# A change to a kernel

A Trainium2 kernel in raw Bass. Each change is traced through the code before it is run; then its result is given, and at the end why.

## The inputs

From the reference program:

~~~python
D_MODEL = 1024
BATCH = 1
SEQ = 256
DEPTH = 2
GRID_W = 64
CTX_LEN = 256
ROPE_THETA = 10000.0
NORM_EPS = 1e-6
SUBLN_EPS = 1e-5
LN_EPS = 1e-5
Q_BLOCK = 128
A_GROUPS = 8
A_WIDTH = D_MODEL // 2
A_GROUP_DIM = A_WIDTH // A_GROUPS
A_CHUNK = 128
B_HEADS = 4
B_HEAD_DIM = 64
B_V_DIM = 2 * B_HEAD_DIM
B_WIDTH = B_HEADS * B_V_DIM
B_QK = B_HEADS * 2 * B_HEAD_DIM
EVEN_IN = 3 * A_WIDTH + 2 * B_QK + 2 * B_WIDTH
EVEN_MIX = A_WIDTH + B_WIDTH
EVEN_SPLITS = (A_WIDTH, 2 * A_WIDTH, 3 * A_WIDTH, 3 * A_WIDTH + B_QK,
               3 * A_WIDTH + 2 * B_QK, 3 * A_WIDTH + 2 * B_QK + B_WIDTH)
C_HEADS = 8
C_NOPE = 128
C_ROPE = 64
C_V = 128
C_Q_RANK = 256
C_KV_RANK = 128
C_WIDTH = C_HEADS * C_V
ODD_IN = C_Q_RANK + C_KV_RANK + C_ROPE + C_WIDTH
ODD_SPLITS = (C_Q_RANK, C_Q_RANK + C_KV_RANK, C_Q_RANK + C_KV_RANK + C_ROPE)
N_EVEN = (DEPTH + 1) // 2
N_ODD = DEPTH // 2
F32 = jnp.float32
GLA_HEADS = 4
GLA_VW = D_MODEL // 2
GLA_DV = GLA_VW // GLA_HEADS
GLA_LORA = 16
def setup_inputs(seed=0):
    out = dict(first_inputs(seed))
    for name, value in second_inputs(seed + 1).items():
        if name != "x":
            out[name + "_2"] = value
    return out
def setup_inputs(seed=0):
    import zlib
    import numpy as np
    out = dict(_drawn_inputs(seed))
    spreads = {}
    factors = {'norm_w': 4.775,
     'ada_b': 3.534,
     'a_bs': 7.172,
     'a_ln_w': 7.886,
     'a_ln_b': 8.0,
     'b_lq1': 4.838,
     'b_lk1': 2.781,
     'b_lq2': 200.0,
     'b_lk2': 4.395,
     'b_subln_w': 6.906,
     'c_q_norm_w': 8.0,
     'c_kv_norm_w': 8.0,
     'gla_a_b_2': 4.827,
     'gla_norm_g_2': 4.761,
     'rwkv_w2_2': 8.0,
     'rwkv_a0_2': 3.099,
     'rwkv_k_k_2': 3.323,
     'rwkv_lnx_g_2': 2.803,
     'rwkv_lnx_b_2': 4.949}
    for name, (base, spread) in spreads.items():
        noise = np.random.default_rng([zlib.crc32(name.encode()), seed]).standard_normal(out[name].shape)
        drawn = base * np.exp(spread * noise) if base else spread * noise
        out[name] = __import__('jax').numpy.asarray(drawn.astype(out[name].dtype))
    for name, factor in factors.items():
        out[name] = (out[name] * factor).astype(out[name].dtype)
    return out
~~~

## The kernel

This version passes the check below. Parts that the changes do not touch are left out, as marked.

~~~python
import math
from contextlib import ExitStack, contextmanager
import numpy as np
import concourse.bass as bass
from concourse import mybir
F32 = mybir.dt.float32
F32R = mybir.dt.float32r
BF16 = mybir.dt.bfloat16
U32 = mybir.dt.uint32
ALU = mybir.AluOpType
ACT = mybir.ActivationFunctionType
AX_X = mybir.AxisListType.X
P = 128
D = 1024
KC = D // P
T = 256
TC = 512
SLOT = 2048
SLOTS = 4
WB = SLOT // KC
# ... lines 21 to 23 left out
BANKS = 8
A_W, A_G = 512, 8
B_H, B_D, B_V = 4, 64, 128
C_H, C_N, C_R, C_V, C_Q, C_KV = 8, 128, 64, 128, 256, 128
G_H, G_K, G_V, G_LORA, G_TAU = 4, 64, 128, 16, 16.0
R_H, R_N = 8, 64
CH = 64
# ... lines 31 to 36 left out
def axial_tables():
    t = np.arange(T)
    half = B_D // 2
# ... lines 40 to 49 left out
def constants():
    i = np.arange(P)
    tiles = lambda a: np.concatenate([a[:P], a[P:]], -1)
# ... lines 53 to 62 left out
    parts["axcos"], parts["axsin"] = tiles(ca), tiles(sa)
# ... lines 64 to 108 left out
NROWS = _o
class Steps:
    def __init__(self, sem):
        self.sem, self.n = sem, 0
    def step(self, ins):
        ins.then_inc(self.sem, 1)
        self.n += 1
        return self.n
    def settle(self, eng, n=None):
        eng.wait_ge(self.sem, self.n if n is None else n)
def spread(ap, axis, n):
    a = ap.unsqueeze(axis)
    shape = list(a.shape)
    shape[axis] = n
    return a.broadcast_to(shape)
class Core:
    def __init__(self, nc, ctx, dram):
# ... lines 126 to 130 left out
        self.bank = [ctx.enter_context(nc.psum_tensor(f"bank{b}", [P, BANK], F32)) for b in range(BANKS)]
        self.landed = [self.sem(f"weights_landed{s}") for s in range(SLOTS)]
        self.filled = self.sem("bank_filled")
        self.drained = {"act": self.sem("act_drained"), "dve": self.sem("dve_drained")}
# ... lines 135 to 140 left out
        self.ndrained = {"act": 0, "dve": 0}
# ... lines 142 to 150 left out
    def sb(self, name, shape, dt=F32):
        self.made[name] = self.made.get(name, 0) + 1
        if self.made[name] > 1:
            name = f"{name}_{self.made[name]}"
        return self.ctx.enter_context(self.nc.sbuf_tensor(name, shape, dt))
    @contextmanager
    def room(self):
        outer = self.ctx
        with ExitStack() as self.ctx:
            yield
        self.ctx = outer
    def sem(self, name):
        return self.whole.enter_context(self.nc.semaphore(name))
    def col(self, name, i=0, n=1):
        o = COL_AT[name][0] + i
        return self.cols[:, o:o + n] if o < COLS2 else self.cols1[:, o - COLS2:o - COLS2 + n]
    def feed(self, sync, count):
# ... lines 168 to 178 left out
    def ask_root(self, dve, x, scale, eps):
        dve.tensor_scalar(x, x, scale, eps, ALU.mult, ALU.add).then_inc(self.radicand, 1)
        self.asked += 1
        dve.wait_ge(self.rooted, self.asked)
        self.dve.step(dve.reciprocal(x, x))
        self.dve.settle(dve)
    def root(self, act, x):
        self.answered += 1
        act.wait_ge(self.radicand, self.answered)
        act.activation(x, x, ACT.Sqrt).then_inc(self.rooted, 1)
    def begin(self):
        self.taken_before = self.taken
# ... lines 191 to 197 left out
class Fills:
    def __init__(self, k, owners):
        self.k, self.owners = k, owners
        self.base = k.nfilled
        self.dbase = dict(k.ndrained)
# ... lines 203 to 207 left out
        k.ndrained.update(seen)
    def bank(self, n):
        return self.k.bank[n % BANKS]
    def wait_free(self, pe, n):
        if n >= BANKS:
            owner, count = self.count[n - BANKS]
            pe.wait_ge(self.k.drained[owner], count)
    def wait_drained(self, eng, n):
        owner, count = self.count[n]
        eng.wait_ge(self.k.drained[owner], count)
    def fill(self, ins):
        ins.then_inc(self.k.filled, 1)
# ... lines 220 to 222 left out
    def drain(self, n, ins):
        ins.then_inc(self.k.drained[self.owners[n]], 1)
class Split:
    def __init__(self, k, widths, ahead=False):
        self.k, self.widths = k, widths
# ... lines 228 to 249 left out
    def low(self, eng, h):
# ... lines 251 to 255 left out
        eng.tensor_tensor(k.lo[g % PARTS][:, 0:n], src, k.hi[g % PARTS][:, 0:n].bitcast(F32), ALU.subtract).then_inc(k.lo_ready, 1)
    def parts(self, pe, h):
        k, g, w = self.k, self.h0 + h, self.widths[h // PARTS]
# ... lines 259 to 263 left out
        mm.then_inc(self.k.consumed, 1)
    def wait_done(self, eng, h):
        eng.wait_ge(self.k.consumed, self.h0 + h + 1)
class Ahead:
    def __init__(self, k):
        self.split = Split(k, [k.plan[k.taken][1] // KC], ahead=True)
        k.split_ahead = PARTS
    def high(self, act):
        for h in range(PARTS):
            self.split.high(act, h)
# ... lines 274 to 280 stand in the diff
    with nc.Block() as block:
        k.begin()
        split = Split(k, widths)
        counts, seen = [], dict(k.ndrained)
        for b in range(n):
# ... lines 286 to 293 stand in the diff
                norm.tensor(pe)
            for b in range(n):
# ... lines 296 to 301 stand in the diff
                        norm.wait_chunk(pe, KC // PARTS * (part + 1) - 1)
                    for i, (kind, arg) in enumerate(outs(b)):
                        bank = k.bank[4 * (b % 2) + i]
                        groups = [(0, widths[b])] if kind == "token" else arg
                        for j, (f0, f1) in enumerate(groups):
                            for c in range(KC // PARTS):
                                cc = KC // PARTS * part + c
                                for q, (wp, xp) in enumerate(((0, 0), (0, 1), (1, 0))):
                                    if kind == "token":
                                        out, lhs, rhs = bank[:, 0:f1], x[xp][:, cc, arg * P:arg * P + P], w[wp][:, c, :]
                                    else:
                                        out, lhs, rhs = bank[0:f1 - f0, j * tokens:(j + 1) * tokens], w[wp][:, c, f0:f1], x[xp][:, cc, 0:tokens]
                                    mm = pe.matmul(out, lhs, rhs, start=(j == 0 and cc == 0 and q == 0),
                                                   stop=(cc == KC - 1 and q == 2), skip_group_check=True)
                    split.done(mm)
        def program(name, eng):
            act, low = name == "act", name == low_on
            if norm and act:
                norm.squares(eng)
            for b in range(-1, n):
                for h in range(PARTS * (b + 1), PARTS * (b + 2)):
                    if h < PARTS * n and act:
                        split.high(eng, h)
                    if h < PARTS * n and low:
                        split.low(eng, h)
                if norm and b == -1 and name != "pool":
                    (norm.scalar if act else norm.vector)(eng)
                if b >= 0 and name != "pool":
                    for i in range(len(outs(b))):
# ... lines 331 to 336 stand in the diff
        @block.vector
        def _(dve):
            program("dve", dve)
        @block.gpsimd
        def _(pool):
            program("pool", pool)
        @block.sync
        def _(sync):
            for dst, src in loads:
                sync.dma_start(dst, src).then_inc(loaded, 16)
            k.feed(sync, n)
            if loads:
                sync.wait_ge(loaded, 16 * len(loads))
def copy(kind, eng, dst, src, func=ACT.Copy):
# ... lines 351 to 353 left out
def plan_columns(k, w, c0, c1):
    for c in range(c0, c1, WB):
        n = min(WB, c1 - c)
        k.plan.append((w.rearrange("(k p) n -> p k n", p=P)[:, :, c:c + n], KC * n))
def setup(k):
    nc, d = k.nc, k.d
    k.h = k.sb("residual", [P, KC, TC])
    k.ones = k.sb("ones", [P, P])
    k.cols1 = k.sb("cols1", [P, NCOLS - COLS2])
    loaded = k.sem("setup_loaded")
    with nc.Block() as block:
        k.begin()
        @block.sync
        def _(sync):
            sync.dma_start(k.cols[:, :], d["cols"][:, 0:COLS2]).then_inc(loaded, 16)
            sync.dma_start(k.cols1[:, :], d["cols"][:, COLS2:NCOLS]).then_inc(loaded, 16)
            k.feed(sync, 0)
        @block.scalar
        def _(act):
            o = CONST_AT["ident"][0]
            act.dma_start(k.ident[:, :], d["const"][:, o:o + P]).then_inc(loaded, 16)
            o = CONST_AT["ones"][0]
            act.dma_start(k.ones[:, :], d["const"][:, o:o + P]).then_inc(loaded, 16)
            act.dma_start(k.h[:, :, 0:T], d["xT"].rearrange("(k p) t -> p k t", p=P)).then_inc(loaded, 16)
            act.dma_start(k.h[:, :, T:TC], d["ctxT"].rearrange("(k p) t -> p k t", p=P)).then_inc(loaded, 16)
            act.wait_ge(loaded, 96)
def modulation(k):
# ... lines 381 to 383 left out
    with k.room():
# ... lines 385 to 387 left out
        ready, turned = k.sem("cond_ready"), k.sem("mod_turned")
        with nc.Block() as block:
# ... lines 390 to 392 left out
            def _(act):
                k.act.step(act.activation(cond[:, :, :].rearrange("p k c -> p (k c)"), k.col("cond", 0, 16), ACT.Silu))
                k.act.settle(act)
                act.activation(parts[:, :, 0:2], cond[:, :, :], ACT.Copy).then_inc(ready, 1)
                for h in range(PARTS * n):
                    split.high(act, h)
            @block.tensor
            def _(pe):
                pe.wait_ge(ready, 2)
                for b in range(n):
                    if b >= BANKS:
                        pe.wait_ge(k.drained["dve"], k.ndrained["dve"] + b - BANKS + 1)
                    for part in range(PARTS):
                        hi, lo = split.parts(pe, PARTS * b + part)
                        for c in range(KC // PARTS):
                            cc = KC // PARTS * part + c
                            pe.matmul(k.bank[b % BANKS][0:4, 0:WB], parts[:, cc, :], hi[:, c, :], start=(cc == 0), stop=False,
                                      skip_group_check=True)
# ... lines 411 to 413 left out
                for layer in range(2):
                    pe.wait_ge(k.drained["dve"], k.ndrained["dve"] + 12 * (layer + 1))
# ... lines 416 to 420 left out
            def _(dve):
                S = k.dve
                dve.wait_ge(ready, 1)
                dve.tensor_tensor(parts[:, :, 2:4], cond[:, :, :], parts[:, :, 0:2].bitcast(F32), ALU.subtract).then_inc(ready, 1)
                for b in range(n + 1):
# ... lines 426 to 428 left out
                    if b >= 1:
                        split.wait_done(dve, PARTS * b - 1)
                        dve.tensor_copy(rowed[:, b - 1, :], k.bank[(b - 1) % BANKS][0:4, 0:WB]).then_inc(k.drained["dve"], 1)
# ... lines 432 to 443 left out
            def _(sync):
                k.feed(sync, n)
        k.ndrained["dve"] += n
class RmsNorm:
    def __init__(self, k, layer, tokens, out, work):
        self.k, self.layer, self.tokens, self.out, self.work = k, layer, tokens, out, work
        self.squared, self.summed, self.scaled, self.rounded, self.ready = (
            k.sem(f"{s}_{layer}") for s in ("squared", "summed", "scaled", "rounded", "normed"))
        self.rstd = k.sb("rms_rstd", [P, tokens])
# ... lines 453 to 455 left out
    def tensor(self, pe):
        k = self.k
        for c in range(KC):
            pe.wait_ge(self.squared, c + 1)
            mm = pe.matmul(k.bank[7][:, 0:self.tokens], k.ones[:, :], self.work[:, c, 0:self.tokens], start=(c == 0), stop=(c == KC - 1))
        mm.then_inc(self.summed, 1)
    def scalar(self, act):
        k = self.k
        k.root(act, self.rstd[:, :])
        for c in range(KC):
# ... lines 466 to 475 left out
            act.activation(self.out[0][:, c, 0:self.tokens], x, ACT.Copy).then_inc(self.rounded, 1)
    def vector(self, dve):
# ... lines 478 to 483 left out
        for c in range(KC + 2):
            if c < KC:
                dve.tensor_tensor(self.work[:, c, 0:n], k.h[:, c, 0:n], self.rstd[:, :], ALU.mult).then_inc(self.scaled, 1)
            if c >= 2:
                dve.wait_ge(self.rounded, c - 1)
                dve.tensor_tensor(lo[:, c - 2, 0:n], self.work[:, c - 2, 0:n], hi[:, c - 2, 0:n].bitcast(F32), ALU.subtract).then_inc(self.ready, 1)
    def wait_chunk(self, pe, c):
        pe.wait_ge(self.ready, c + 1)
# ... lines 492 to 496 left out
        def _(pe):
            norm.tensor(pe)
        @block.gpsimd
        def _(pool):
            ahead.low(pool)
        @block.scalar
        def _(act):
            norm.squares(act)
            ahead.high(act)
            norm.scalar(act)
        @block.vector
        def _(dve):
            norm.vector(dve)
        @block.sync
        def _(sync):
            k.feed(sync, 0)
def project_out(k, src, tokens, update, name):
    per = 2 if tokens == T else 1
    outs = [("feature", [(0, P), (P, 2 * P)])] if per == 2 else [("feature", [(0, P)]), ("feature", [(P, 2 * P)])]
    project(k, src, tokens, [WB] * (D // WB), lambda b: outs,
            lambda kind, eng, b, i, bank: update(eng, 2 * b + i, bank), lambda b, i: "dve")
def to_feature_major(k, jobs, name, project_next=False):
# ... lines 519 to 521 left out
    with nc.Block() as block:
# ... lines 523 to 530 left out
        def _(pe):
            for n, (sources, _) in enumerate(jobs):
                fills.wait_free(pe, n)
                for j, s in enumerate(sources):
                    w = s.shape[1]
                    mm = pe.transpose(fills.bank(n)[0:w, j * P:j * P + P], s, k.ident[:, :])
                fills.fill(mm)
# ... lines 538 to 548 left out
        def _(dve):
            for n in range(0 if pairs else 1, len(jobs), 1 if pairs else 2):
                fills.wait_full(dve, n)
                if pairs:
                    dve.wait_ge(highs, n + 1)
                    fills.drain(n, dve.tensor_tensor(jobs[n][1][1], views(n), jobs[n][1][0].bitcast(F32), ALU.subtract))
# ... lines 555 to 557 left out
        def _(pool):
            if ahead:
                ahead.low(pool)
        @block.sync
        def _(sync):
            k.feed(sync, 0)
def rope_axial(eng, k, x, cos, sin, heads, tmp, S=None):
    S = S or k.pool
    xv = x.rearrange("p (h s e d) -> p (h s) e d", h=heads, s=2, e=2)
    tv = tmp.rearrange("p (h s e d) -> p (h s) e d", h=heads, s=2, e=2)
    x4 = x.rearrange("p (h s e d) -> p h s e d", h=heads, s=2, e=2)
    t4 = tmp.rearrange("p (h s e d) -> p h s e d", h=heads, s=2, e=2)
    s4 = sin.rearrange("p (s e d) -> p s e d", s=2, e=2)
    for s in range(2):
        for e in range(2):
            S.step(eng.tensor_tensor(t4[:, :, s, e, :], x4[:, :, s, 1 - e, :], spread(s4[:, s, e, :], 1, heads), ALU.mult))
    S.settle(eng)
    x3, t3 = x.rearrange("p (h d) -> p h d", h=heads), tmp.rearrange("p (h d) -> p h d", h=heads)
# ... lines 576 to 673 stand in the diff
    n_units = len(units)
    prob = k.sb("prob", [P, 3, 2, TC])
    pT = k.sb("pT", [P, 2, TC])
    mx = k.sb("mx", [P, 3, 2])
    sums = k.sb("sums", [P, 3, 2])
    ss = k.sb("ss", [P, len(units)])
    junk = k.sb("junk", [P, B_V])
    scored, maxed, exped = k.sem("scored"), k.sem("maxed"), k.sem("exped")
    combined, turned, turned_out = k.sem("combined"), k.sem("turned"), k.sem("turned_out")
    mixed, squared, finished = k.sem("attended"), k.sem("out_squared"), k.sem("finished")
    keys = lambda m: (0, TC) if m < 2 else (T, TC)
    with nc.Block() as block:
        k.begin()
        @block.tensor
        def _(pe):
# ... lines 689 to 706 left out
            def attend(u):
# ... lines 708 to 716 left out
                mm.then_inc(mixed, 1)
# ... lines 718 to 725 left out
        def _(act):
            for u in range(n_units + 4):
# ... lines 728 to 736 left out
                if 2 <= u <= n_units + 1:
# ... lines 738 to 740 left out
                    if w >= 2:
                        act.wait_ge(mixed, w - 1)
                    act.activation(pT[:, w % 2, 0:b - a], k.bank[4 * (w % 2) + 2][:, 0:b - a], ACT.Copy).then_inc(turned_out, 1)
                if u >= 4:
                    w = u - 4
                    act.wait_ge(mixed, w + 1)
# ... lines 747 to 754 left out
        def _(dve):
            S = k.dve
            def maxes(u):
# ... lines 758 to 764 left out
                dve.tensor_scalar(mx[:, u % 3, :], mx[:, u % 3, :], -(B_D ** -0.5), None, ALU.mult).then_inc(maxed, 1)
            def combine(u):
# ... lines 767 to 774 left out
                dve.scalar_tensor_tensor(out=p0, in0=p1, scalar=s[:, 1:2], in1=p0, op0=ALU.mult, op1=ALU.add).then_inc(combined, 1)
            def finish(u):
# ... lines 777 to 779 left out
                dve.tensor_tensor(out, k.bank[4 * (u % 2) + 3][:, 0:B_V], row("subln_w"), ALU.mult).then_inc(finished, 1)
# ... lines 781 to 796 left out
        def _(sync):
            k.feed(sync, 0)
def attention(k, units, n_keys, scores_of, value_of, scale, bias_of, store, name):
# ... lines 800 to 807 left out
    normed, turned, turned_out = k.sem(f"normed_{name}"), k.sem(f"turned_{name}"), k.sem(f"turned_out_{name}")
    mixed, stored = k.sem(f"attended_{name}"), k.sem(f"stored_{name}")
# ... lines 810 to 884 left out
        def _(pool):
            ahead.low(pool)
        @block.sync
        def _(sync):
            k.feed(sync, 0)
def odd_project(k, xn, cq, ckv, zT, norm):
    def outs(b):
# ... lines 892 to 894 left out
    def store(name, eng, b, i, bank):
# ... lines 896 to 900 left out
def latent_norms(k, cq, ckv, row, const):
    nc = k.nc
    tmp = k.sb("odd_tmp", [P, C_Q])
# ... lines 904 to 932 left out
        def _(act):
            k.root(act, ss[:, 0:2])
            k.root(act, ss[:, 2:6])
        @block.sync
        def _(sync):
            k.feed(sync, 0)
def odd_queries(k, cqT, ckvT, qnT, qr, knT, v):
    nc = k.nc
    with nc.Block() as block:
# ... lines 942 to 947 left out
        def piece(n):
# ... lines 949 to 957 left out
            m, half = divmod(i, 2)
            return v[:, m, 512 * half:512 * half + 512], bank[:, :]
        @block.tensor
        def _(pe):
            for n, (kind, g, i) in enumerate(jobs):
# ... lines 963 to 981 left out
                else:
                    m, half = divmod(i, 2)
# ... lines 984 to 988 left out
        def _(act):
            for n in range(0, len(jobs), 2):
                dst, src = piece(n)
                fills.wait_full(act, n)
                fills.drain(n, act.activation(dst, src, ACT.Copy))
        @block.vector
        def _(dve):
            for n in range(1, len(jobs), 2):
                dst, src = piece(n)
                fills.wait_full(dve, n)
                fills.drain(n, dve.tensor_copy(dst, src))
        @block.sync
        def _(sync):
            k.feed(sync, 3)
def rotate_queries(k, qr, const):
    nc = k.nc
    tmp = k.sb("qrope_tmp", [P, 2, C_H * C_R])
    with nc.Block() as block:
# ... lines 1007 to 1011 left out
        def _(pool):
            rotate(pool, k.pool, 0)
        @block.vector
        def _(dve):
            rotate(dve, k.dve, 1)
        @block.sync
        def _(sync):
            k.feed(sync, 0)
def load(k, name, pairs):
    nc = k.nc
    loaded = k.sem(f"loaded_{name}")
    with nc.Block() as block:
        k.begin()
        @block.sync
        def _(sync):
            k.feed(sync, 0)
        @block.scalar
        def _(act):
            for dst, src in pairs:
                act.dma_start(dst, src).then_inc(loaded, 16)
            act.wait_ge(loaded, 16 * len(pairs))
def first_block(k):
    nc, d = k.nc, k.d
    h = k.h
    def residual(layer):
        def update(dve, n, bank):
            for s in range(2):
                c, o, which = (n, h[:, n, s * T:s * T + T], s) if layer == 0 else (n + s, h[:, n + s, 0:T], 0)
                ins = dve.scalar_tensor_tensor(out=o, in0=bank[:, s * T:s * T + T], scalar=k.mod[:, layer, 16 + c, which:which + 1],
                                               in1=o, op0=ALU.mult, op1=ALU.add)
                if s == 0:
                    k.dve.step(ins)
            return ins
        return update
    with k.room():
        rows = k.sb("rows", [P, NROWS])
        consts = k.sb("consts", [P, 2 * 128])
        wsT = k.sb("wsT", [P, A_G, P])
# ... lines 1050 to 1057 stand in the diff
            mix = k.sb("mix", [P, 4, D])
            with k.room():
                proj = k.sb("proj", [P, 4, 7 * A_W])
# ... lines 1061 to 1069 stand in the diff
                for c0, dst in ((3 * A_W, qT), (4 * A_W, kT)):
                    for m in range(4):
                        jobs.append(([proj[:, m, c0 + P * f:c0 + P * f + P] for f in range(4)], dst[:, :, m * P:m * P + P]))
                to_feature_major(k, jobs, "even_qk")
                with k.room():
                    diff_attention(k, proj, qT, kT, row, nlam[:, :], mix)
            mixT = k.sb("mixT_hi", [P, KC, TC], F32R), k.sb("mixT_lo", [P, KC, TC], F32R)
            jobs = [([mix[:, m, 512 * g + P * f:512 * g + P * f + P] for f in range(4)],
                     tuple(x[:, 4 * g:4 * g + 4, m * P:m * P + P] for x in mixT)) for g in range(2) for m in range(4)]
            to_feature_major(k, jobs, "even_mix", True)
            project_out(k, mixT, TC, residual(0), "even")
        with k.room():
# ... lines 1082 to 1084 left out
            with k.room():
                xn = k.sb("xn1_hi", [P, KC, TC], F32R), k.sb("xn1_lo", [P, KC, TC], F32R)
                odd_project(k, xn, cq, ckv, zT, RmsNorm(k, 1, TC, xn, k.sb("square1", [P, KC, TC])))
            with k.room():
                latent_norms(k, cq, ckv, row, const)
            cqT = k.sb("cqT", [P, 2, T])
            ckvT = k.sb("ckvT", [P, 2, TC])
# ... lines 1092 to 1097 left out
            knT = k.sb("knT", [P, C_H, TC])
# ... lines 1099 to 1110 left out
            def store(dve, unit, bank):
                m, hd = unit
                t = slice(m * P, m * P + P)
                gated = zT[:, hd, t]
# ... lines 1115 to 1126 left out
class LayerNorm:
    def __init__(self, k, g, b, name, work):
        self.k, self.g, self.b = k, g, b
        self.y = k.y
        self.work, self.mean, self.rstd = work[:, 0:KC, :], work[:, KC, :], work[:, KC + 1, :]
        self.summed, self.centred, self.squared, self.scaled, self.rounded, self.ready = (
            k.sem(f"{s}_{name}") for s in ("ln_summed", "ln_centred", "ln_squared", "ln_scaled", "ln_rounded", "ln_ready"))
# ... lines 1134 to 1142 left out
    def squares(self, act):
        for c in range(KC):
            act.wait_ge(self.centred, c + 1)
            act.activation(self.work[:, c, :], self.y[:, c, :], ACT.Square).then_inc(self.squared, 1)
# ... lines 1147 to 1155 left out
    def final(self, act):
        k = self.k
        k.root(act, self.rstd)
        for c in range(KC):
            act.wait_ge(self.scaled, c + 1)
            x = self.work[:, c, :]
            act.activation(x, x, ACT.Identity, bias=k.col(self.b[0], self.b[1] + c), scale=k.col(self.g[0], self.g[1] + c)).then_inc(self.rounded, 1)
    def vector(self, dve, final=False):
        k, S = self.k, self.k.dve
# ... lines 1165 to 1167 left out
        for c in range(KC):
            dve.tensor_tensor(self.y[:, c, :], self.y[:, c, :], self.mean, ALU.subtract).then_inc(self.centred, 1)
# ... lines 1170 to 1174 left out
        for c in range(KC + 2):
            if c < KC:
                dve.tensor_tensor(self.work[:, c, :], self.y[:, c, :], self.rstd, ALU.mult).then_inc(self.scaled, 1)
# ... lines 1178 to 1182 left out
GLA_BLOCKS = [256, 256, 256, 256, 256, 256, 16]
RWKV_BLOCKS = [256] * 6 + [160]
RW = 2 * G_H * G_K + 2 * G_H * G_V + G_LORA
def recurrent_project(k, b, loads):
    widths = GLA_BLOCKS + RWKV_BLOCKS
    feature = [("feature", [(0, P), (P, 2 * P)])]
    def outs(blk):
# ... lines 1190 to 1194 left out
    def owner(blk, i):
        return "act" if blk in (0, 4, 5, 7, 9, 11) else "dve"
    def store(kind, eng, blk, i, bank):
# ... lines 1198 to 1208 left out
    project(k, (k.xh, k.xl), T, widths, outs, store, owner, loads=loads)
def recurrent_prepare(k, b, const):
# ... lines 1211 to 1229 left out
    with nc.Block() as block:
        k.begin()
        @block.gpsimd
        def _(pool):
            k.pool.step(shift_in(pool, k.pool, raw, shift, 8, 12))
            pool.wait_ge(exps, 3)
            k.pool.step(pool.tensor_tensor(A(b["gki"]), A(b["gk"]), A(b["gneg"]), ALU.mult))
            k.pool.step(pool.tensor_tensor(A(b["gko"]), A(b["gk"]), A(b["gout"]), ALU.mult))
            pool.wait_ge(exps, 4)
            k.pool.step(pool.tensor_tensor(A(b["rt"]), raw[:, 0:4, :], A(b["dec"]), ALU.mult))
# ... lines 1240 to 1295 left out
        def _(dve):
# ... lines 1297 to 1319 left out
            for f in range(2):
                ins = dve.tensor_tensor_scan(b["gla"][:, f, :], const("within"), b["gla"][:, f, :], 0.0, ALU.mult, ALU.add)
# ... lines 1322 to 1326 left out
            for f in range(2):
                x = b["gla"][:, f, :].rearrange("p (c t) -> p c t", t=CH)
                ins = dve.tensor_tensor(b["gout"][:, f, :].rearrange("p (c t) -> p c t", t=CH),
# ... lines 1330 to 1337 left out
            for f in range(4):
                ins = dve.tensor_tensor_scan(b["cum"][:, f, :], const("within"), b["la"][:, f, :], 0.0, ALU.mult, ALU.add)
# ... lines 1340 to 1373 left out
        def _(sync):
            k.feed(sync, 0)
def unit(m, h, heads):
    return m * heads + (h % 2) * (heads // 2) + h // 2
def chunk_matrices(k, b, mask):
# ... lines 1379 to 1381 left out
    kinds = [("XT", "bt", "at", "joinT1", 8), ("LT", "bt", "at", "before", 8), ("X", "at", "bt", "join1", 8),
# ... lines 1383 to 1389 left out
        def _(pool):
            pool.memset(b["Z"][:, :, :], 0.0).then_inc(filled, 1)
            for name in ("LT", "MakT", "MrkT", "AT", "S"):
                pool.memset(b[name][:, :, :], 0.0).then_inc(filled, 1)
            k.pool.step(pool.memset(k.ones, 1.0))
            k.pool.settle(pool)
        @block.scalar
        def _(act):
            for name in ("XT", "X"):
                act.activation(b[name][:, :, :], spread(k.ident[:, :], 1, 16), ACT.Copy).then_inc(copied, 1)
            act.wait_ge(filled, 1)
            zeros = b["Z"].rearrange("p a b -> p (a b)")[:, 0:P]
            act.activation(b["MrbT"][:, :, :], spread(zeros, 1, 16), ACT.Copy).then_inc(copied, 1)
# ... lines 1403 to 1422 left out
        def _(sync):
            k.feed(sync, 0)
# ... lines 1425 to 1429 left out
    for _ in levels:
# ... lines 1431 to 1459 left out
        def _(act):
            for i, _ in enumerate(levels):
                for g in range(4):
                    n = 12 * i + g
                    fills.wait_full(act, n)
                    fills.drain(n, act.activation(W[:, 4 * g:4 * g + 4, :], fills.bank(n)[:, :].rearrange("p (u t) -> p u t", u=4), ACT.Copy))
# ... lines 1466 to 1475 left out
        def _(sync):
            k.feed(sync, 0)
def recurrences(k, b):
# ... lines 1479 to 1483 left out
    outs, outs_out = k.sem("chunk_outputs"), k.sem("chunk_outputs_drained")
    rows = lambda h: slice(64 * (h % 2), 64 * (h % 2) + 64)
    half = lambda even, odd, h: k.bank[odd if h % 2 else even][:, (h // 2) * 64:(h // 2) * 64 + 64]
    parity = lambda x, q, n: x.rearrange("p (j q e) -> p j q e", q=2, e=n)[:, :, q, :]
    by_head = lambda x, n: x.rearrange("p (j e) -> p j e", e=n)
    with nc.Block() as block:
        k.begin()
        @block.tensor
        def _(pe):
# ... lines 1493 to 1502 left out
            for c in range(T // CH):
# ... lines 1504 to 1540 left out
                for h in range(8):
                    pe.matmul(half(2, 6, h)[r, :], b["rt"][rows(h), h // 2, t], b["Z"][rows(h), h // 2, :], start=False, stop=False,
                              skip_group_check=True)
# ... lines 1544 to 1571 left out
                S.step(dve.tensor_tensor(b["S"][:, :, :], b["S"][:, :, :], spread(b["gdec"][:, :, last], 2, P), ALU.mult))
                S.settle(dve)
                dve.wait_ge(s3, 2 * c + 1)
                dve.tensor_tensor(b["S"][:, :, :], b["S"][:, :, :], k.bank[5][:, 0:2 * P].rearrange("p (f e) -> p f e", f=2),
                                  ALU.add).then_inc(s3_out, 1)
# ... lines 1577 to 1596 left out
        def _(sync):
            k.feed(sync, 0)
# ... lines 1599 to 1601 left out
    ss, mean, var = k.small_f32[:, 0:8], k.small_f32[:, 8:24], k.small_f32[:, 24:40]
# ... lines 1603 to 1608 left out
        def _(act):
            k.root(act, ss[:, :])
            k.root(act, var[:, :])
# ... lines 1612 to 1643 left out
        def _(sync):
            k.feed(sync, 0)
# ... lines 1646 to 1668 left out
        const = lambda name: cpart[:, P + 2:P + 2 + T]
# ... lines 1670 to 1673 left out
        mix = k.sb("mix2", [P, 2, D])
# ... lines 1675 to 1748 left out
    half = cos.shape[1]
# ... lines 1750 to 1766 left out
        def _(dve):
            for m in range(2):
                rotate_halves(dve, k.dve, b["kw"][:, m, 0:I_D], 1, const("cosI", m), const("sinI", m), tmp_q)
                k.dve.step(dve.tensor_copy(b["ki2"][:, m, 0:I_D], b["kw"][:, m, 0:I_D]))
                k.dve.step(dve.tensor_copy(b["ki2"][:, m, I_D:2 * I_D], b["kw"][:, m, 0:I_D]))
                rotate_halves(dve, k.dve, b["q"][:, m, :], S_H, const("cosA", m), const("sinA", m), tmp_q)
                k.dve.step(dve.tensor_scalar(b["wi"][:, m, :], b["kw"][:, m, I_D:I_D + I_H], I_H ** -0.5 * I_D ** -0.5, None, ALU.mult))
        @block.gpsimd
        def _(pool):
            for m in range(2):
                rotate_halves(pool, k.pool, b["kv"][:, m, 0:S_D], 1, const("cosA", m), const("sinA", m), tmp_i)
                rotate_halves(pool, k.pool, b["qi"][:, m, :], I_H, const("cosI", m), const("sinI", m), tmp_i)
        @block.sync
        def _(sync):
            k.feed(sync, 0)
# ... lines 1782 to 1790 left out
        def _(pe):
            for n, (h, m) in enumerate(units):
                r = slice(64 * (h % 2), 64 * (h % 2) + 64)
                if n >= BANKS:
                    pe.wait_ge(rectified, n - BANKS + 1)
                pe.matmul(k.bank[n % BANKS][:, 0:T], b["qiT"][r, h // 2, m * P:m * P + P], b["ki2T"][r, :],
                          start=True, stop=True).then_inc(scored, 1)
        @block.scalar
        def _(act):
            for n, (h, m) in enumerate(units):
                act.wait_ge(scored, n + 1)
                if n >= 4:
                    act.wait_ge(used, n - 3)
                act.activation(relu[:, (n // 2) % 2, m, :], k.bank[n % BANKS][:, 0:T], ACT.Relu).then_inc(rectified, 1)
# ... lines 1805 to 1835 left out
        def _(sync):
            k.feed(sync, 0)
# ... lines 1838 to 1846 left out
            def const(name, m=None):
                o, n = CONST_AT[name]
                if m is None:
                    return cs[:, o - n0:o - n0 + n].rearrange("p (m t) -> p m t", m=2)
                return cs[:, o - n0 + m * (n // 2):o - n0 + (m + 1) * (n // 2)]
# ... lines 1852 to 1888 left out
HALF_J = P_N // 2
# ... lines 1890 to 1911 left out
        self.half = self.scratch(512).bitcast(U32).rearrange("p (m s n) -> p m s n", m=2, s=2)
# ... lines 1913 to 1916 left out
        self.gate = self.scratch(256).rearrange("p (m i n) -> p m i n", m=2, i=P_H)
# ... lines 1918 to 1943 left out
    def begin(self):
        k = self.k
        k.begin()
        self.b0, self.h0 = k.taken, k.nparts
        assert k.fed == self.b0 + SLOTS, "the ring is full of the first slots"
        k.taken += 2 * STREAM
        k.nparts += 2 * STREAM * PARTS
        k.free_at += [(k.lo_ready, self.h0 + PARTS * (b + 1)) for b in range(2 * STREAM)]
# ... lines 1952 to 2059 left out
    def down_slot(self, act, r, s, gated=False, last=False):
# ... lines 2061 to 2099 left out
        k, S = self.k, self.k.dve
        s, v16, i16, i16f, cand, best, pos, half, halff, pick, gate = (
            self.s, self.v16, self.i16, self.i16f, self.cand, self.best, self.pos, self.half, self.halff, self.pick, self.gate)
# ... lines 2103 to 2145 left out
        S, gate = self.k.dve, self.gate
# ... lines 2147 to 2153 left out
        k, S = self.k, self.k.dve
# ... lines 2155 to 2248 left out
    def gpsimd(self, pool):
        with pool.Fori(0, POOL_ROUNDS) as r:
            for s in range(ROUND):
                for q in range(PARTS):
                    self.low(pool, r, s, q)
        pool.wait_ge(self.applied, 2 * HALF_J)
        self.k.pool.step(pool.memset(self.k.ones, 1.0))
        self.k.pool.settle(pool)
# ... lines 2257 to 2278 left out
        norm = LayerNorm(k, ("mix_g", 8 * layer), ("mix_b", 8 * layer), f"mix{layer}", view(HALF_J, KC + 2))
# ... lines 2280 to 2284 left out
            def _(pe):
                peer.tensor(pe)
            @block.scalar
            def _(act):
                peer.scalar(act)
            @block.vector
            def _(dve):
                peer.vector(dve)
            @block.gpsimd
            def _(pool):
                peer.gpsimd(pool)
            @block.sync
            def _(sync):
                peer.sync(sync)
# ... lines 2299 to 2326 left out
    norm = LayerNorm(k, ("ffn_g", 8), ("ffn_b", 8), "ffn1", k.sb("ln_work", [P, KC + 2, T]))
# ... lines 2328 to 2331 left out
        def _(pe):
            norm.tensor(pe)
        @block.scalar
        def _(act):
            norm.squares(act)
            norm.final(act)
        @block.vector
        def _(dve):
            norm.vector(dve, final=True)
        @block.sync
        def _(sync):
            for c in range(0, KC, 2):
                sync.wait_ge(norm.rounded, c + 2)
                sync.dma_start(out.rearrange("(k p) t -> p k t", p=P)[:, c:c + 2, :], norm.work[:, c:c + 2, :]).then_inc(stored, 16)
            sync.wait_ge(stored, 16 * (KC // 2))
# ... lines 2347 to 2410 left out
~~~

## The check

Each version is built for the chip and then run in the instruction-level simulator with its race detector on. The run must end, and the outputs must be finite and agree with the reference within bounds. A version can fail by a data race, a semaphore race, a deadlock, NaN or inf, wrong values, a read of memory that it has not written, or a refusal by the build. The simulator fills memory that was never written with NaN and refuses most reads of bytes that still belong to an earlier tile.

## Change 1, to the kernel above

~~~diff
--- before.py
+++ after.py
@@ -274,7 +274,7 @@
     def low(self, pool):
         for h in range(PARTS):
             self.split.low(pool, h)
-def project(k, x, tokens, widths, outs, store, owner, low_on="pool", norm=None, loads=()):
+def project(k, x, tokens, widths, outs, store, owner, low_on="pool", norm=None, loads=(), beside=None):
     nc = k.nc
     n = len(widths)
     loaded = k.sem(f"loaded{k.taken}") if loads else None
@@ -286,8 +286,9 @@
             for i in range(len(outs(b))):
                 seen[owner(b, i)] += 1
             counts.append(dict(seen))
-        before = dict(k.ndrained)
         k.ndrained.update(seen)
+        if beside:
+            beside.begin(counts, loaded, 16 * len(loads))
         @block.tensor
         def _(pe):
             if norm:
@@ -296,6 +297,8 @@
                 if b >= 2:
                     for name in ("act", "dve"):
                         pe.wait_ge(k.drained[name], counts[b - 2][name])
+                if beside:
+                    beside.tensor(pe, b)
                 for part in range(PARTS):
                     w = split.parts(pe, PARTS * b + part)
                     if norm and b == 0:
@@ -331,6 +334,8 @@
                         if owner(b, i) == name:
                             split.wait_done(eng, PARTS * b + PARTS - 1)
                             store(name, eng, b, i, k.bank[4 * (b % 2) + i]).then_inc(k.drained[name], 1)
+                if beside and b >= 0:
+                    {"act": beside.scalar, "dve": beside.vector, "pool": beside.gpsimd}[name](eng, b)
         @block.scalar
         def _(act):
             program("act", act)
@@ -576,98 +581,113 @@
     S.step(eng.tensor_tensor(x3, x3, spread(cos, 1, heads), ALU.mult))
     S.settle(eng)
     S.step(eng.tensor_tensor(x3, x3, t3, ALU.add))
-def even_project(k, xn, proj, norm):
+def even_project(k, xn, proj, norm, beside, loads):
     kinds = ["gelu"] * 4 + ["silu"] * 2 + ["copy"] * 6 + ["silu"] * 2
     def store(name, eng, b, i, bank):
         func = {"gelu": ACT.Gelu, "silu": ACT.Silu, "copy": ACT.Copy}[kinds[b]]
         return copy(name, eng, proj[:, i, b * WB:b * WB + WB], bank[:, 0:WB], func)
     project(k, xn, TC, [WB] * 14, lambda b: [("token", m) for m in range(TC // P)], store,
-            lambda b, i: "dve" if kinds[b] == "copy" else "act", norm=norm)
-def spatial_gating(k, proj, wsT, row, const, mix, lam):
-    nc = k.nc
-    tmp = k.sb("rope_tmp", [P, B_H * 2 * B_D])
-    vn = k.sb("vn", [P, 2, A_W])
-    stats = k.sb("stats", [P, 4, 6])
-    mean = k.sb("mean", [P, 4, 2])
-    rstd = k.sb("rstd", [P, 4])
-    lsum = k.sb("lsum", [P, 2])
-    lprod = k.sb("lprod", [P, 2 * B_D])
-    normed = k.sem("v_normed")
-    mixed = k.sem("v_mixed")
-    gated = k.sem("gated")
-    lams = k.sem("lambda_sums")
-    tiles = TC // P
-    with nc.Block() as block:
-        k.begin()
-        @block.gpsimd
-        def _(pool):
-            for m in range(T // P):
-                cos, sin = const("axcos")[:, m * B_D:m * B_D + B_D], const("axsin")[:, m * B_D:m * B_D + B_D]
-                for c0 in (3 * A_W, 4 * A_W):
-                    rope_axial(pool, k, proj[:, m, c0:c0 + 512], cos, sin, 2 * B_H, tmp[:, :])
-                    k.pool.settle(pool)
-        @block.tensor
-        def _(pe):
-            for m in range(tiles):
-                pe.wait_ge(normed, m + 1)
-                if m >= 2:
-                    pe.wait_ge(gated, m - 1)
-                for g in range(A_G):
-                    mm = pe.matmul(k.bank[m % 2][:, g * 64:g * 64 + 64], wsT[:, g, :], vn[:, m % 2, g * 64:g * 64 + 64],
-                                   start=True, stop=True)
-                mm.then_inc(mixed, 1)
-        @block.vector
-        def _(dve):
-            S = k.dve
-            def norm(m):
-                v = proj[:, m, A_W:2 * A_W]
-                x = vn[:, m % 2, :]
-                if m >= 2:
-                    dve.wait_ge(mixed, m - 1)
-                S.step(dve.tensor_scalar(x, v, mean[:, m, 0:1], rstd[:, m:m + 1], ALU.subtract, ALU.mult))
-                S.settle(dve)
-                S.step(dve.tensor_tensor(x, x, row("a_ln_w"), ALU.mult))
-                S.settle(dve)
-                dve.tensor_tensor(x, x, row("a_ln_b"), ALU.add).then_inc(normed, 1)
-            def gate(m):
-                dve.wait_ge(mixed, m + 1)
-                out = mix[:, m, 0:A_W]
-                o3 = out.rearrange("p (g d) -> p g d", g=A_G)
-                dve.tensor_tensor(o3, k.bank[m % 2][:, :].rearrange("p (g d) -> p g d", g=A_G),
-                                  spread(k.col("a_bs", 0, 8), 2, 64), ALU.add).then_inc(gated, 1)
-                dve.wait_ge(gated, m + 1)
-                S.step(dve.tensor_tensor(out, out, proj[:, m, 0:A_W], ALU.mult))
-                S.settle(dve)
-                S.step(dve.tensor_tensor(out, out, proj[:, m, 2 * A_W:3 * A_W], ALU.mult))
-            S.step(dve.tensor_tensor(lprod[:, :], row("lq1", 128), row("lk1", 128), ALU.mult))
-            S.settle(dve)
-            dve.tensor_reduce(lsum[:, :], lprod[:, :].rearrange("p (a b) -> p a b", a=2), AX_X, ALU.add).then_inc(lams, 1)
-            for m in range(tiles):
-                S.step(dve.bn_stats(stats[:, m, :], proj[:, m, A_W:2 * A_W]))
-            S.settle(dve)
-            for m in range(tiles):
-                S.step(dve.bn_aggr(mean[:, m, :], stats[:, m, :]))
-            S.settle(dve)
-            S.step(dve.tensor_copy(rstd[:, :], mean[:, :, 1]))
-            S.settle(dve)
-            k.ask_root(dve, rstd[:, :], 1.0, 1e-5)
-            norm(0)
-            for m in range(tiles):
-                if m + 1 < tiles:
-                    norm(m + 1)
-                gate(m)
-            dve.wait_ge(lams, 2)
-            S.step(dve.tensor_tensor(lam, lsum[:, 1:2], lsum[:, 0:1], ALU.subtract))
-            S.settle(dve)
-            S.step(dve.tensor_scalar(lam, lam, -(0.8 - 0.6 * math.exp(0.0)), None, ALU.add))
-        @block.scalar
-        def _(act):
-            act.wait_ge(lams, 1)
-            act.activation(lsum[:, :], lsum[:, :], ACT.Exp).then_inc(lams, 1)
-            k.root(act, rstd[:, :])
-        @block.sync
-        def _(sync):
-            k.feed(sync, 0)
+            lambda b, i: "dve" if kinds[b] == "copy" else "act", norm=norm, beside=beside, loads=loads)
+SPATIAL_AT = 7
+class SpatialGating:
+    def __init__(self, k, proj, wsT, row, const, mix, lam, rms):
+        self.rms = rms
+        self.k, self.proj, self.wsT, self.row, self.const, self.mix, self.lam = k, proj, wsT, row, const, mix, lam
+        self.tmp = mix[:, 0, A_W:2 * A_W]
+        self.vn = mix[:, 1:3, A_W:2 * A_W]
+        self.lprod = mix[:, 3, A_W:A_W + 2 * B_D]
+        self.stats = k.sb("stats", [P, 4, 6])
+        self.mean = k.sb("mean", [P, 4, 2])
+        self.rstd = k.sb("rstd", [P, 4])
+        self.lsum = k.sb("lsum", [P, 2])
+        self.normed, self.mixed, self.gated, self.lams = (k.sem(n) for n in ("v_normed", "v_mixed", "gated", "lambda_sums"))
+    def begin(self, counts, loaded, n_loaded):
+        self.counts, self.loaded, self.n_loaded = counts, loaded, n_loaded
+    def half(self, m, s):
+        return self.k.bank[4 * ((SPATIAL_AT + m) % 2) + s][:, WB:2 * WB].rearrange("p (g d) -> p g d", g=4)
+    def tensor(self, pe, b):
+        m = b - SPATIAL_AT
+        if 2 <= m < 6:
+            pe.wait_ge(self.gated, m - 1)
+        if not 0 <= m < 4:
+            return
+        pe.wait_ge(self.loaded, self.n_loaded)
+        pe.wait_ge(self.normed, m + 1)
+        for g in range(A_G):
+            mm = pe.matmul(self.half(m, g // 4)[:, g % 4, :], self.wsT[:, g, :], self.vn[:, m % 2, g * 64:g * 64 + 64],
+                           start=(g % 4 == 0), stop=(g % 4 == 3), skip_group_check=True)
+        mm.then_inc(self.mixed, 1)
+    def scalar(self, act, b):
+        if b == 4:
+            act.wait_ge(self.lams, 1)
+            act.activation(self.lsum[:, :], self.lsum[:, :], ACT.Exp).then_inc(self.lams, 1)
+            self.k.root(act, self.rstd[:, :])
+    def gpsimd(self, pool, b):
+        if b < 10:
+            return
+        k = self.k
+        m, c0 = (b - 10) // 2, (3 * A_W, 4 * A_W)[b % 2]
+        pool.wait_ge(self.loaded, self.n_loaded)
+        pool.wait_ge(k.drained["dve"], self.counts[9]["dve"])
+        cos, sin = self.const("axcos")[:, m * B_D:m * B_D + B_D], self.const("axsin")[:, m * B_D:m * B_D + B_D]
+        rope_axial(pool, k, self.proj[:, m, c0:c0 + 512], cos, sin, 2 * B_H, self.tmp)
+        k.pool.settle(pool)
+    def norm(self, dve, m):
+        S, x = self.k.dve, self.vn[:, m % 2, :]
+        if m >= 2:
+            dve.wait_ge(self.mixed, m - 1)
+        S.step(dve.tensor_scalar(x, self.proj[:, m, A_W:2 * A_W], self.mean[:, m, 0:1], self.rstd[:, m:m + 1], ALU.subtract, ALU.mult))
+        S.settle(dve)
+        S.step(dve.tensor_tensor(x, x, self.row("a_ln_w"), ALU.mult))
+        S.settle(dve)
+        dve.tensor_tensor(x, x, self.row("a_ln_b"), ALU.add).then_inc(self.normed, 1)
+    def gate(self, dve, m):
+        S, out = self.k.dve, self.mix[:, m, 0:A_W]
+        dve.wait_ge(self.mixed, m + 1)
+        o3 = out.rearrange("p (s g d) -> p s g d", s=2, g=4)
+        for s in range(2):
+            ins = dve.tensor_tensor(o3[:, s, :, :], self.half(m, s), spread(self.k.col("a_bs", 4 * s, 4), 2, 64), ALU.add)
+            if s == 0:
+                S.step(ins)
+        ins.then_inc(self.gated, 1)
+        S.settle(dve)
+        dve.wait_ge(self.gated, m + 1)
+        S.step(dve.tensor_tensor(out, out, self.proj[:, m, 0:A_W], ALU.mult))
+        S.settle(dve)
+        S.step(dve.tensor_tensor(out, out, self.proj[:, m, 2 * A_W:3 * A_W], ALU.mult))
+    def vector(self, dve, b):
+        k, S = self.k, self.k.dve
+        if b == 4:
+            dve.wait_ge(self.loaded, self.n_loaded)
+            dve.wait_ge(self.rms.ready, KC)
+            S.step(dve.tensor_tensor(self.lprod, self.row("lq1", 128), self.row("lk1", 128), ALU.mult))
+            S.settle(dve)
+            dve.tensor_reduce(self.lsum[:, :], self.lprod.rearrange("p (a b) -> p a b", a=2), AX_X, ALU.add).then_inc(self.lams, 1)
+            dve.wait_ge(k.drained["act"], self.counts[3]["act"])
+            for m in range(4):
+                S.step(dve.bn_stats(self.stats[:, m, :], self.proj[:, m, A_W:2 * A_W]))
+            S.settle(dve)
+            for m in range(4):
+                S.step(dve.bn_aggr(self.mean[:, m, :], self.stats[:, m, :]))
+            S.settle(dve)
+            S.step(dve.tensor_copy(self.rstd[:, :], self.mean[:, :, 1]))
+            S.settle(dve)
+            k.ask_root(dve, self.rstd[:, :], 1.0, 1e-5)
+        m = b - SPATIAL_AT
+        if m == -2:
+            self.norm(dve, 0)
+        if m == -1:
+            self.norm(dve, 1)
+            dve.wait_ge(k.drained["act"], self.counts[5]["act"])
+        if 0 <= m < 4:
+            self.gate(dve, m)
+        if 0 <= m < 2:
+            self.norm(dve, m + 2)
+        if m == 4:
+            dve.wait_ge(self.lams, 2)
+            S.step(dve.tensor_tensor(self.lam, self.lsum[:, 1:2], self.lsum[:, 0:1], ALU.subtract))
+            S.settle(dve)
+            S.step(dve.tensor_scalar(self.lam, self.lam, -(0.8 - 0.6 * math.exp(0.0)), None, ALU.add))
 def diff_attention(k, proj, qT, kT, row, nlam, mix):
     nc = k.nc
     units = [(m, h) for m in range(TC // P) for h in range(B_H)]
@@ -1050,8 +1070,7 @@
         row = lambda name, n=None: rows[:, ROW_AT[name][0]:ROW_AT[name][0] + (n or ROW_AT[name][1])]
         const = lambda name: consts[:, 0:128] if name == "axcos" else consts[:, 128:256]
         o = CONST_AT["axcos"][0]
-        load(k, "rows1", [(rows[:, :], d["rows"].partition_broadcast(P)), (consts[:, :], d["const"][:, o:o + 256]),
-                          (wsT[:, :, :], d["a_wsT"])])
+        loads = [(rows[:, :], d["rows"].partition_broadcast(P)), (consts[:, :], d["const"][:, o:o + 256]), (wsT[:, :, :], d["a_wsT"])]
         modulation(k)
         nlam = k.sb("nlam", [P, 1])
         with k.room():
@@ -1061,9 +1080,8 @@
                 with k.room():
                     xn = k.sb("xn_hi", [P, KC, TC], F32R), k.sb("xn_lo", [P, KC, TC], F32R)
                     work = mix.rearrange("p m n -> p (m n)").rearrange("p (c t) -> p c t", c=KC)
-                    even_project(k, xn, proj, RmsNorm(k, 0, TC, xn, work))
-                with k.room():
-                    spatial_gating(k, proj, wsT, row, const, mix, nlam[:, :])
+                    rms = RmsNorm(k, 0, TC, xn, work)
+                    even_project(k, xn, proj, rms, SpatialGating(k, proj, wsT, row, const, mix, nlam[:, :], rms), loads)
                 qT = k.sb("qT", [P, B_H, TC])
                 kT = k.sb("kT", [P, B_H, TC])
                 jobs = []
~~~

### Trace

1. The diff, hunk by hunk.
- `project` gains `beside`, drops `before`, and calls `beside.begin(counts, loaded, 16 * len(loads))`.
- PE calls `beside.tensor(pe, b)` ahead of block b's matmuls. ACT, DVE and Pool call their hook after block b's stores.
- `even_project` passes `beside` and `loads`.
- `spatial_gating` becomes `SpatialGating`. `tmp`, `vn` and `lprod` move into `mix[:, :, 512:1024]`. The spatial matmuls write columns 256:512 of banks `4*((7+m)%2)+s`. Semaphores: `normed`, `mixed`, `gated`, `lams`, `loaded`, `drained`, `rms.ready`, `radicand`, `rooted`.
- `first_block`: the `rows1` load block goes and its three DMAs move into `project`; the spatial block goes.

2. Removed load. `rows`, `consts` and `wsT` now land on `loaded`, full at 48. PE waits 48 before reading `wsT`, DVE at b=4 before `row("lq1")`, Pool before `const`. The printed lines of `modulation` and `RmsNorm` read `k.col`, `k.mod` and `k.h`, not `row`; the rest of them is left out. Sync issues the loads before `k.feed`, so they wait on nothing. `before` appears in no printed line.

3. Aliasing of `work`. `work[:, c, :]` is `mix` flat c*512..c*512+512, so `tmp` is chunk 1, `vn` chunks 3 and 5, `lprod` chunk 7, and gate outputs chunks 0, 2, 4, 6. Are they overwritten while RmsNorm still reads them? The last reader per chunk is DVE's `lo` subtract, which increments `ready` and follows `rounded` (ACT's copy), itself after `scaled`. `dve.wait_ge(self.rms.ready, KC)` at b=4 covers all eight. Pool writes `tmp` after `drained["dve"] >= counts[9]["dve"]`, incremented by DVE stores issued after that wait, so the order carries over.

4. Drain counts. Kinds: b 0-5 and 12-13 on ACT, b 6-11 on DVE, four stores each. Relative to the base, ACT counts are 4, 8, ..., 24 at b=5, then 28 and 32; DVE counts are 4 at b=6 up to 24 at b=11. `bn_stats` reads `proj` columns 512:1024, blocks 2-3, after `counts[3]["act"]`. `gate` reads columns 0:512 and 1024:1536, blocks 0-1 and 4-5, after `counts[5]["act"]` waited at b=6. Rope reads 1536:2560, blocks 6-9, after `counts[9]["dve"]`. Rope cases: b=10 gives m=0, c0=1536; b=11 m=0, 2048; b=12 m=1, 1536; b=13 m=1, 2048, the four cases of the old loop. Other engines meanwhile write `proj` columns from 2560 up, which are disjoint.

5. Banks, m=0 (b=7). `half(0, s)` is banks 4, 5; block 7 uses `4*(7%2)+i` = banks 4..7, columns 0:256. The last user of banks 4, 5 is block 5, drained by ACT, and PE has waited `counts[5]` just before the hook. m=1 (b=8): banks 0, 1 after `counts[6]`. m=2 (b=9): banks 4, 5, last read by `gate(0)`; the hook waits `gated >= 1`. m=3 (b=10): `gated >= 2`. b=11 waits `gated >= 3` before block 11 overwrites banks 4, 5; b=12 waits `gated >= 4` for banks 0, 1. `gated` rides on the s=1 read; does it cover the s=0 read? The Trainium skill (PSUM — Partial Sum Buffer) states the VectorE queue is strict FIFO, while completion signals belong on the producing instruction. The s=0 read only steps `k.dve`, and `S.settle` comes after the `gated` increment. The same shape appears in `residual.update`, printed unchanged: s=0 steps `k.dve`, s=1 carries `drained`. The order rests on in-order DVE execution of two reads, which is a small residual risk.

6. Bank conflict while `gate(m)` reads. DVE reaches `gate(m)` after its stores of block 7+m, each behind `split.wait_done(eng, PARTS*b+PARTS-1)`, signalled by the block's last matmul. Blocks 7-10 are DVE-owned, so ACT reads none of these banks. PE is by then on block b+1 in the other four banks, and re-enters at b+2 only past the `gated` wait. No two engines meet in one bank.

7. Written bits. The spatial matmul has `start=(g % 4 == 0)`: g=0 clears bank s=0's bits, and g=1..3 overwrite clear columns 320:512; g=4 does the same on bank s=1. The projection's `start` at cc=0, q=0 then clears bits in the same bank. By the Trainium skill (PSUM — Partial Sum Buffer) that clears bits and leaves data, and matmuls run in program order. The spatial results in 256:512 are complete and survive. No projection group is open when the spatial start fires, since block b-2 has ended and the other parity uses other banks. Each `wsT[:, g, :]` is [128,128] against [128,64], all fp32 as before.

8. `vn` double buffer. norm(0) at b=5 writes slot 0, norm(1) at b=6 slot 1, norm(2) at b=7 slot 0 after `mixed >= 1`, norm(3) at b=8 slot 1 after `mixed >= 2`. PE waits `normed >= m+1`. `rstd` is final after `ask_root` settles at b=4; `mean` was settled earlier. Both directions are ordered.

9. Deadlock check. Which engine runs `split.low`: `low_on="pool"`. ACT per trip: high(b+1), stores(b), hook. At b=4 ACT waits `lams >= 1` and `radicand`; DVE's b=4 hook needs only `loaded`, `ready` and ACT's block 3 drains, all earlier, so ACT resumes and issues high(6). PE at b=7 needs `normed >= 1`, from DVE at b=5. PE at b=8 needs `normed >= 2`: DVE stores block 6, then norm(1). DVE then waits ACT's block 5 stores, which follow high(6). PE at b=9 needs `gated >= 1` and `normed >= 3`: DVE at b=7 needs only block 7. PE at b=10: DVE at b=8. Pool at b=10 has issued low(11), waits for block 9 drains, which need only low(9); low(12) follows the first rope. The waits inside `split.high` and `low` are left out. No cycle shows.

10. Root counters. Build order is ACT program, then DVE. ACT: RmsNorm root is answer N+1, spatial N+2. DVE asks in the same order, N+1 at b=-1 and N+2 at b=4. The waits are monotone and matched. `lams`: reduce gives 1, Exp gives 2, DVE waits 2 at b=11.

11. `gate` internals. Both adds complete via `S.settle` and `gated >= m+1` before the multiplies; `a_bs` columns 4s..4s+4 match groups 4s..4s+3; shapes are [P,4,64] each, with one PSUM input. The last multiply of `gate` is unsettled, but the next DVE work touches other bytes, and the block end follows before `mix` is reused by `diff_attention`.

12. Space. `tmp`, `vn`, `lprod` cost nothing now; 96+32+16+8 bytes are added beside `xn`. The total cannot be formed. The DVE ops with two SBUF inputs all start at partition 0.

13. Weighing. No certain fault was found. The riskiest new access is PE re-entering banks 4, 5 and 0, 1 while `gate` reads their upper halves, closed by `pe.wait_ge(self.gated, m - 1)` for m 2..5; the aliasing of `work` is closed by `dve.wait_ge(self.rms.ready, KC)`. The forecast is a pass, with a race on the s=0 read as the main remaining chance.

Verdict before the run: it passes the check (chance of passing: 80 in 100).

### Result

The version passed the check. It also gave the right result on a Trainium2 chip.

## Why change 1 passed

A near version failed with a data race:

~~~text
PsumBankConflict: PSUM bank conflict (core 0): DVE READ(bank4) and the earlier PE WRITE(bank4) both use PSUM bank 4, partitions 0-31, and nothing orders them: the earlier instruction is PE instruction #1212 and engine DVE is only synchronized with PE instructions through #1208.
Prior Instruction I-2206 :  PE Matmult out=[dt.float32@bank4_set+448:[[512, 128], [1, 64]]] in=[dt.float32@mix_set+1728:[[4096, 128], [1, 64]], dt.float32@wsT_set+384:[[1024, 128], [1, 128]]] start_tensor_calc=True stop_tensor_calc=True tile_size=(128, 128) tile_position=(0, 0) 
[cut]
~~~

From that version to this one (the hunks that bear on the fault; 4 others are left out):

~~~diff
--- before.py
+++ after.py
@@ -298,4 +298,6 @@
                     for name in ("act", "dve"):
                         pe.wait_ge(k.drained[name], counts[b - 2][name])
+                if beside:
+                    beside.tensor(pe, b)
                 for part in range(PARTS):
                     w = split.parts(pe, PARTS * b + part)
@@ -316,6 +318,4 @@
                                                    stop=(cc == KC - 1 and q == 2), skip_group_check=True)
                     split.done(mm)
-                if beside:
-                    beside.tensor(pe, b)
         def program(name, eng):
             act, low = name == "act", name == low_on
~~~

The weak place is the PSUM bank shared by block b's projection (columns 0:256) and the spatial matmuls (columns 256:512). DVE's store of block b waits only on `split.wait_done(eng, PARTS * b + PARTS - 1)`, which `consumed` signals from the block's last matmul. The Trainium skill (PSUM — Partial Sum Buffer) states that two engines in one bank and quadrant collide even at different addresses, and that matmuls complete in program order. With `beside.tensor(pe, b)` ahead of `for part in range(PARTS)`, that wait also covers the spatial writes.

The near version called the hook after `split.done(mm)`. The message fits b=7, m=0, g=3 (b=9, m=2, g=3 would give the same offsets, and the near version's other lines are not printed): bank4 offset 448 = 256 + 3·64, `wsT` offset 384 = 3·128, and `mix` offset 1728 = 1024 + 512 + 3·64, which is `vn` slot 0. DVE is synchronized through #1208, likely block 7's last matmul; #1212 is four later, the fourth spatial matmul. The DVE read is likely block 7's store of `bank[:, 0:WB]`, since `gate` waits on `mixed`. Message and skill page agree on the rule; no chip run of the near version is shown. In the kernel before the change no matmul followed a block's last one in its banks until the `counts[b - 2]` wait.

The trace in hindsight. The forecast was right. Steps 6 and 7 hold the deciding facts, but no step tested DVE's stores against the spatial writes; step 13 ranked the `gated` wait first.

Step 9 has two false "only" claims. "DVE's b=4 hook needs only `loaded`, `ready` and ACT's block 3 drains": `ask_root` also waits `rooted`. "block 9 drains, which need only low(9)": PE also waits `counts[7]`, `gated >= 1` and `normed >= 3`. Neither forms a cycle. Step 2 is wrong that the printed lines of `modulation` and `RmsNorm` read `k.mod`: none of them does, and nothing rested on it.

Steps 2, 9 and 12 rested on left-out lines; the run settles deadlock and space. The race detector accepted step 5's s=0 read; the correct chip result supports it without proving the order.

To carry over. When extra matmuls are put into unused columns of a PSUM bank that another engine drains, find the last matmul whose increment the draining engine has waited for before that drain, and check that every PE write to that bank and quadrant is issued before it or after a wait on the drain.
